# A change to a kernel

A Trainium2 kernel in Tile for eight cores. Each change is traced through the code before it is run; then its result is given, and at the end why.

## The inputs

From the reference program:

~~~python
D_MODEL = 1024
BATCH = 1
SEQ = 512
DEPTH = 2
HEAD_DIM = 64
N_DIFF = 4
DIFF_V = 2 * HEAD_DIM
N_FOX = 8
N_SB = 8
N_BRANCH = 3
D_FF = 2816
Q_BLOCK = 128
EPS = 1e-6
SUBLN_EPS = 1e-5
A_QK = N_DIFF * 2 * HEAD_DIM
W_A = N_DIFF * DIFF_V
W_B = N_FOX * HEAD_DIM
W_C = N_SB * HEAD_DIM
IN_SIZES = (A_QK, A_QK, W_A, W_B, W_B, W_B, N_FOX, W_C, W_C, W_C, N_BRANCH * D_MODEL)
N_IN = 9 * 512 + N_FOX + N_BRANCH * D_MODEL
kernel_name = "hybrid_diff_fox_stickbreak_macaron"
_drawn_inputs = setup_float32
def setup_float32(seed: int = 0) -> dict:
    key = jax.random.key(0)
    ks = jax.random.split(key, 24)
    f32 = jnp.float32
    def nrm(k, shape, fan_in):
        return jax.random.normal(k, shape, f32) * fan_in ** -0.5
    def gain(k, shape):
        return 1.0 + 0.05 * jax.random.normal(k, shape, f32)
    return {
        "x": jax.random.normal(ks[0], (BATCH, SEQ, D_MODEL), f32),
        "ffn1_norm": gain(ks[1], (DEPTH, D_MODEL)),
        "ffn1_w1": nrm(ks[2], (DEPTH, D_MODEL, D_FF), D_MODEL),
        "ffn1_w3": nrm(ks[3], (DEPTH, D_MODEL, D_FF), D_MODEL),
        "ffn1_w2": nrm(ks[4], (DEPTH, D_FF, D_MODEL), D_FF),
        "mix_norm": gain(ks[5], (DEPTH, D_MODEL)),
        "w_in": nrm(ks[6], (DEPTH, D_MODEL, N_IN), D_MODEL),
        "forget_bias": jax.random.uniform(ks[7], (DEPTH, N_FOX), f32, 1.0, 4.0),
        "diff_lq1": 0.1 * jax.random.normal(ks[8], (DEPTH, HEAD_DIM), f32),
        "diff_lk1": 0.1 * jax.random.normal(ks[9], (DEPTH, HEAD_DIM), f32),
        "diff_lq2": 0.1 * jax.random.normal(ks[10], (DEPTH, HEAD_DIM), f32),
        "diff_lk2": 0.1 * jax.random.normal(ks[11], (DEPTH, HEAD_DIM), f32),
        "diff_subln": gain(ks[12], (DEPTH, DIFF_V)),
        "proj_a": nrm(ks[13], (DEPTH, W_A, D_MODEL), W_A),
        "proj_b": nrm(ks[14], (DEPTH, W_B, D_MODEL), W_B),
        "proj_c": nrm(ks[15], (DEPTH, W_C, D_MODEL), W_C),
        "w_out": nrm(ks[16], (DEPTH, D_MODEL, D_MODEL), D_MODEL),
        "ffn2_norm": gain(ks[17], (DEPTH, D_MODEL)),
        "ffn2_w1": nrm(ks[18], (DEPTH, D_MODEL, D_FF), D_MODEL),
        "ffn2_w3": nrm(ks[19], (DEPTH, D_MODEL, D_FF), D_MODEL),
        "ffn2_w2": nrm(ks[20], (DEPTH, D_FF, D_MODEL), D_FF),
        "final_norm": gain(ks[21], (D_MODEL,)),
    }
def setup_float32(seed=0):
    import zlib
    import numpy as np
    out = dict(_drawn_inputs(seed))
    spreads = {}
    factors = {'diff_lq1': 3.531, 'diff_lk2': 3.203}
    for name, (base, spread) in spreads.items():
        noise = np.random.default_rng([zlib.crc32(name.encode()), seed]).standard_normal(out[name].shape)
        drawn = base * np.exp(spread * noise) if base else spread * noise
        out[name] = __import__('jax').numpy.asarray(drawn.astype(out[name].dtype))
    for name, factor in factors.items():
        out[name] = (out[name] * factor).astype(out[name].dtype)
    return out
def setup_inputs():
    return {k: jnp.asarray(v).astype(jnp.bfloat16) for k, v in setup_float32(0).items()}
~~~

## The kernel

This version passes the check below.

~~~python
import math
import concourse.bass as bass
from concourse import mybir
BF = mybir.dt.bfloat16
F32 = mybir.dt.float32
I32 = mybir.dt.int32
OP = mybir.AluOpType
AF = mybir.ActivationFunctionType
AX = mybir.AxisListType
G = [list(range(8))]
ALL8 = ("core_a", "core_b", "hbm")
NEG = -1.0e30
NCH = 4
P = 128
HS = 352
DEPTH = 2
SET_SILU = "silu_and_others"
SET_EXP = "natural_log_exp_and_others"
def input_shard_spec():
    spec = {}
    for f in ("ffn1", "ffn2"):
        spec[f + "_w1"] = (None, None, ALL8)
        spec[f + "_w3"] = (None, None, ALL8)
        spec[f + "_w2"] = (None, ALL8, None)
    for p in ("proj_a", "proj_b", "proj_c"):
        spec[p] = (None, None, ALL8)
    spec["w_out"] = (None, ALL8, None)
    return spec
class Step:
    def __init__(self, eng, dur, deps=(), after=None, lat=0.2, bank=None, n=0, tab=None):
        self.eng, self.dur, self.deps, self.after, self.lat = eng, dur, deps, after, lat
        self.bank, self.n, self.tab = bank, n, tab
class Planner:
    TABLE = 1.3
    KEEP = 2.0
    def __init__(self, banks, load_table):
        self.tab, self.load_table = None, load_table
        self.engine, self.events, self.threads = {}, {}, []
        self.banks = {k: [0.0] * n for k, n in banks.items()}
        self.held, self.now = {k: 0 for k in banks}, 0.0
    def add(self, prio, gen):
        step = next(gen, None)
        if step is not None:
            self.threads.append([prio, gen, step, 0.0])
    def start(self, th):
        step, ready = th[2], th[3]
        if step.after is not None:
            ready = max(step.after, default=0.0)
        for d in step.deps:
            if isinstance(d, float):
                ready = max(ready, d)
            elif d not in self.events:
                return None
            else:
                ready = max(ready, self.events[d])
        if step.n:
            avail = sorted(self.banks[step.bank])
            if len(avail) < step.n:
                return None
            ready = max(ready, avail[step.n - 1])
        t = max(ready, self.engine.get(step.eng, 0.0))
        return t + self.KEEP if step.tab and step.tab != self.tab else t
    def run(self):
        while self.threads:
            best = None
            for th in self.threads:
                t = self.start(th)
                if t is not None and (best is None or (t, th[0]) < best[0]):
                    best = ((t, th[0]), th)
            assert best is not None, "no step can be placed: %s" % [(th[0], th[2].eng, th[2].deps) for th in self.threads]
            (t, _), th = best
            step = th[2]
            if step.n:
                held = self.banks[step.bank]
                held.sort()
                del held[: step.n]
            if step.tab and step.tab != self.tab:
                self.load_table(step.tab)
                self.tab = step.tab
                t += self.TABLE - self.KEEP
            self.now = t
            self.engine[step.eng] = t + step.dur
            self.fin = th[3] = t + step.dur + step.lat
            try:
                th[2] = th[1].send(self.fin)
            except StopIteration:
                self.threads.remove(th)
class Kernel:
    def __init__(self, tc, ins, outs, pool, cpool, psum, pid):
        self.tc, self.nc, self.ins, self.outs = tc, tc.nc, ins, outs
        self.pool, self.cpool, self.psum = pool, cpool, psum
        self.pid = pid
        self.head = pid // 2
        self.half = pid % 2
    def free(self, bank, n=1):
        self.plan.banks[bank].extend([self.plan.fin] * n)
    def set(self, *key):
        self.plan.events[key] = self.plan.fin
    def bank(self, dtype=F32):
        return self.psum.tile([P, 512], dtype, tag="b", bufs=6, name="b")
    def small(self, n=128, dtype=F32):
        return self.psum.tile([P, n], dtype, tag="n", bufs=2, name="n")
    def load_x(self):
        nc, x = self.nc, self.ins["x"]
        xb = self.cpool.tile([P, NCH, P], BF, name="xb")
        flat = x[0].rearrange("(c r t) (b f) -> r (t b) c f", c=NCH, r=8, b=8)
        nc.sync.dma_start(out=xb[:], in_=flat[bass.ds(self.pid, 1)].rearrange("o p c f -> (o p) c f"))
        self.h = self.cpool.tile([P, NCH, P], F32, name="h")
        self.xb = xb
    def consts(self):
        nc, cp = self.nc, self.cpool
        self.ident = cp.tile([P, P], BF, name="ident")
        nc.gpsimd.memset(self.ident[:], 1.0)
        nc.gpsimd.affine_select(out=self.ident[:], in_=self.ident[:], compare_op=OP.is_equal, fill=0.0, base=0, pattern=[[-1, P]], channel_multiplier=1)
        self.bd = cp.tile([P, P], F32, name="bd")
        nc.gpsimd.memset(self.bd[:], 1.0 / 1024.0)
        v = self.bd[:].rearrange("p (t b) -> p t b", b=8)
        nc.gpsimd.affine_select(out=v, in_=v, compare_op=OP.is_ge, fill=0.0, base=0, pattern=[[-8, 16], [0, 8]], channel_multiplier=1)
        nc.gpsimd.affine_select(out=v, in_=v, compare_op=OP.is_ge, fill=0.0, base=7, pattern=[[8, 16], [0, 8]], channel_multiplier=-1)
        self.gm = {}
        self.load_gain("ffn1_norm")
    def load_gain(self, name):
        nc = self.nc
        src = self.ins[name]
        n = 2 if len(src.shape) == 2 else 1
        src = src[:, :] if n == 2 else src[:].unsqueeze(0)
        t = self.cpool.tile([P, n, P], BF, name=f"g_{name}")
        g = src.rearrange("l (b f) -> b l f", b=8)
        for l in range(n):
            nc.scalar.dma_start(out=t[:, l, :], in_=g[:, l, :].unsqueeze(0).broadcast_to([16, 8, P]))
            self.gm[name, l if n == 2 else None] = t[:, l, :]
    def consts2(self):
        nc, cp, ins = self.nc, self.cpool, self.ins
        gp = nc.gpsimd
        self.negtri = cp.tile([P, P], BF, name="negtri")
        gp.memset(self.negtri[:], -1.0)
        gp.affine_select(out=self.negtri[:], in_=self.negtri[:], compare_op=OP.is_ge, fill=0.0, base=0, pattern=[[-1, P]], channel_multiplier=1)
        self.negone = cp.tile([P, P], BF, name="negone")
        gp.memset(self.negone[:], -1.0)
        self.one = cp.tile([P, P], BF, name="one")
        gp.memset(self.one[:], 1.0)
        self.tri32 = cp.tile([P, P], F32, name="tri32")
        gp.memset(self.tri32[:], 1.0)
        gp.affine_select(out=self.tri32[:], in_=self.tri32[:], compare_op=OP.is_ge, fill=0.0, base=0, pattern=[[1, P]], channel_multiplier=-1)
        self.mqk = cp.tile([P, P], BF, name="mqk")
        gp.memset(self.mqk[:], 0.0)
        gp.affine_select(out=self.mqk[:], in_=self.mqk[:], compare_op=OP.is_ge, fill=NEG, base=0, pattern=[[-1, P]], channel_multiplier=1)
        self.mkq = cp.tile([P, P], BF, name="mkq")
        gp.memset(self.mkq[:], 0.0)
        gp.affine_select(out=self.mkq[:], in_=self.mkq[:], compare_op=OP.is_gt, fill=NEG, base=0, pattern=[[1, P]], channel_multiplier=-1)
        self.sel = cp.tile([P, 2, 64], BF, name="sel")
        for s in range(2):
            gp.tensor_copy(self.sel[:, s, :], self.ident[:, bass.ds(self.half * 64, 64)])
        slopes = cp.tile([P, 4], F32, name="slopes")
        for h in range(4):
            gp.memset(slopes[:, h : h + 1], 2.0 ** (-8.0 * (h + 1) / 4))
        self.slope = cp.tile([P, 1], F32, name="slope")
        gp.tensor_copy(self.slope[:], slopes[:, bass.ds(self.head, 1)])
        self.pos = cp.tile([P, 384], BF, name="pos")
        gp.memset(self.pos[:], 0.0)
        self.pf = cp.tile([P, 384], F32, name="pf")
        gp.iota(self.pf[:].rearrange("p (a b) -> p a b", a=3), pattern=[[128, 3], [0, 128]], base=-384, channel_multiplier=0, allow_small_or_imprecise_dtypes=True)
        self.pl = cp.tile([P, 384], F32, name="pl")
        gp.iota(self.pl[:].rearrange("p (a b) -> p a b", a=3), pattern=[[0, 3], [1, 128]], base=0, channel_multiplier=0, allow_small_or_imprecise_dtypes=True)
        self.eps_sub = cp.tile([P, 1], F32, name="eps_sub")
        gp.memset(self.eps_sub[:], 1e-5)
        self.qf, self.qs, self.qd = [], [], []
        for i in range(2):
            a = cp.tile([P, P], BF, name=f"qf{i}")
            gp.memset(a[64:128, :], 0.0)
            gp.memset(a[64:65, :], -1.0)
            gp.memset(a[96:97, :], -1.0)
            self.qf.append(a)
            b = cp.tile([P, P], BF, name=f"qs{i}")
            gp.memset(b[0:64, :], 0.0)
            self.qs.append(b)
            d = cp.tile([P, P], BF, name=f"qd{i}")
            gp.memset(d[0:64, 64:128], 0.0)
            gp.memset(d[64:128, 0:64], 0.0)
            self.qd.append(d)
        self.kf = cp.tile([P, 512], BF, name="kf")
        gp.memset(self.kf[64:128, :], 0.0)
        self.ks = cp.tile([P, 512], BF, name="ks")
        gp.memset(self.ks[0:64, :], 0.0)
        self.kd = cp.tile([P, 512], BF, name="kd")
        self.vd = cp.tile([P, NCH, P], BF, name="vd")
        self.vfs = cp.tile([P, NCH, P], BF, name="vfs")
    def consts3(self):
        nc, cp, ins = self.nc, self.cpool, self.ins
        gp = nc.gpsimd
        vec = {}
        for nm in ("diff_lq1", "diff_lk1", "diff_lq2", "diff_lk2"):
            vec[nm] = cp.tile([P, 2, 64], BF, name=nm)
            nc.scalar.dma_start(out=vec[nm][:].rearrange("p l f -> p (l f)"), in_=ins[nm][:, :].flatten().unsqueeze(0).broadcast_to([P, 128]))
        gb = cp.tile([P, 2], BF, name="subb")
        for l in range(DEPTH):
            nc.scalar.dma_start(out=gb[:, l : l + 1], in_=ins["diff_subln"][l : l + 1, :].rearrange("o d -> d o"))
        fb = cp.tile([P, 16], BF, name="fb")
        nc.scalar.dma_start(out=fb[:], in_=ins["forget_bias"][:, :].flatten().unsqueeze(0).broadcast_to([P, 16]))
        for nm in ("mix_norm", "ffn2_norm", "final_norm"):
            self.load_gain(nm)
        self.lamc, self.subg, self.fb = [], [], []
        self.eye64 = cp.tile([P, 64], BF, name="eye64")
        self.mdf = cp.tile([P, P], BF, name="mdf")
        yield Step("DVE", 0.1, after=[14.0])
        nc.vector.tensor_tensor(self.eye64[:], self.ident[:, 0:64], self.ident[:, 64:128], OP.add)
        yield Step("DVE", 0.7)
        nc.vector.tensor_scalar(self.pos[0:1, :], self.pf[0:1, :], self.slope[0:1, :], None, OP.mult)
        nc.vector.tensor_scalar(self.pos[32:33, :], self.pl[32:33, :], self.slope[32:33, :], None, OP.mult)
        yield Step("DVE", 0.3)
        nc.vector.scalar_tensor_tensor(self.mdf[:], self.pl[:, 0:128], self.slope[:], self.mqk[:], OP.mult, OP.add)
        pr = cp.tile([P, 2, 2, 64], F32, name="lamp")
        s = cp.tile([P, 4], F32, name="lams")
        yield Step("DVE", 0.8)
        nc.vector.tensor_tensor(pr[:, :, 0, :], vec["diff_lq1"][:], vec["diff_lk1"][:], OP.mult)
        nc.vector.tensor_tensor(pr[:, :, 1, :], vec["diff_lq2"][:], vec["diff_lk2"][:], OP.mult)
        nc.vector.reduce_sum(s[:], pr[:].rearrange("p l i f -> p (l i) f"), axis=AX.X)
        for l in range(DEPTH):
            lam_init = 0.8 - 0.6 * math.exp(-0.3 * l)
            g = cp.tile([P, 1], F32, name=f"subg{l}")
            nc.vector.tensor_scalar(g[:], gb[:, l : l + 1], 1.0 - lam_init, None, OP.mult)
            self.subg.append(g)
            f32b = cp.tile([P, 1], F32, name=f"fbo{l}")
            gp.tensor_copy(f32b[:], fb[:, bass.ds(self.pid + l * 8, 1)])
            self.fb.append(f32b)
            w = cp.tile([P, 1], F32, name=f"lamc{l}")
            gp.memset(w[0:64, :], 1.0)
            self.lamc.append(w)
        e = cp.tile([P, 4], F32, name="lame")
        yield Step("ACT", 0.1, deps=[("mix", 0, 0)], tab=SET_EXP)
        nc.scalar.activation(e[:], s[:], AF.Exp)
        yield Step("DVE", 0.2)
        for l in range(DEPTH):
            lam_init = 0.8 - 0.6 * math.exp(-0.3 * l)
            nc.vector.scalar_tensor_tensor(self.lamc[l][64:128, :], e[64:128, 2 * l + 1 : 2 * l + 2], -lam_init, e[64:128, 2 * l : 2 * l + 1], OP.add, OP.subtract)
        self.set("consts")
    def ffn_loads(self, name, l):
        nc, cp, ins = self.nc, self.cpool, self.ins
        slot = {("ffn1", 0): 0, ("ffn2", 0): 1, ("ffn1", 1): 2, ("ffn2", 1): 0}[name, l]
        if slot not in self.wset:
            w1 = cp.tile([P, 8, 384], BF, name=f"w1_{slot}")
            w3 = cp.tile([P, 8, 384], BF, name=f"w3_{slot}")
            w2 = cp.tile([P, 3, 1024], BF, name=f"w2_{slot}")
            for t in (w1, w3):
                nc.vector.memset(t[:, :, HS:384], 0.0)
            nc.vector.memset(w2[96:128, 2, :], 0.0)
            self.wset[slot] = (w1, w3, w2)
        w1, w3, w2 = self.wset[slot]
        s2 = ins[name + "_w2"][l]
        out = []
        for t, nm in ((w1, "_w1"), (w3, "_w3")):
            src = ins[name + nm][l].rearrange("(k p) n -> p k n", p=P)
            for q in range(4):
                out.append((0.55, t[:, 2 * q : 2 * q + 2, 0:HS], src[:, 2 * q : 2 * q + 2, :]))
        for m in range(2):
            out.append((0.8, w2[:, m, :], s2[m * P : m * P + P, :]))
        out.append((0.6, w2[0:96, 2, :], s2[256:352, :]))
        return (w1, w3, w2), out
    def mix_loads(self, l):
        nc, cp, ins = self.nc, self.cpool, self.ins
        w = cp.tile([P, 8, 1160], BF, name=f"win{l}")
        src = ins["w_in"][l].rearrange("(k p) n -> p k n", p=P)
        out = []
        def ld(dst, n, base, idx, step):
            for q in range(0, 8, 4):
                out.append((n / 176, w[:, q : q + 4, dst : dst + n], src[:, q : q + 4, bass.ds(idx * step + base, n)]))
        ld(384, 64, 2048, self.pid, 64)
        ld(448, 64, 3592, self.pid, 64)
        ld(256, 64, 1536, self.pid, 64)
        ld(320, 64, 3080, self.pid, 64)
        ld(128, 128, 512, self.head, 128)
        ld(0, 128, 0, self.head, 128)
        ld(896, 128, 1024, self.head, 128)
        ld(1024, 64, 2560, self.pid, 64)
        ld(1088, 64, 4104, self.pid, 64)
        out.append((0.45, w[:, :, 1152:1160], src[:, :, 3072:3080]))
        for g in range(3):
            ld(512 + g * 128, 128, 4616 + g * 1024, self.pid, 128)
        pa = cp.tile([P, 4, P], BF, name=f"pa{l}")
        out.append((0.73, pa[:], ins["proj_a"][l].rearrange("(h p) n -> p h n", p=P)))
        pb = cp.tile([P, 8, P], BF, name=f"pb{l}")
        self.pads.append(pb[64:128])
        out.append((0.73, pb[0:64], ins["proj_b"][l].rearrange("(h p) n -> p h n", p=64)))
        pc = cp.tile([P, 8, P], BF, name=f"pc{l}")
        self.pads.append(pc[0:64])
        out.append((0.73, pc[64:128], ins["proj_c"][l].rearrange("(h p) n -> p h n", p=64)))
        wo = cp.tile([P, 1024], BF, name=f"wo{l}")
        out.append((0.8, wo[:], ins["w_out"][l]))
        return (w, pa, pb, pc, wo), out
    def loader(self):
        slot = 11.0
        for gap, deps, key, loads in self.loads:
            for dur, dst, src in loads:
                yield Step("SP", 0.05, after=[slot], deps=deps)
                slot = max(slot, self.plan.now) + dur * gap
                ins = self.nc.sync.dma_start(out=dst, in_=src)
                if self.last_pe is not None:
                    info = mybir.DependencyInfo(mybir.DependencyClass.Sync, mybir.DependencyReason.DATA)
                    self.tc.add_manual_dep(ins.ins, self.last_pe.ins.name, info, reason="load pacing")
            self.plan.events[("w",) + key] = self.plan.now + 2.0
    def mm(self, *args, **kw):
        self.last_pe = self.nc.tensor.matmul(*args, **kw)
    def allgather(self, dst, src, c):
        with self.tc.collective(replica_groups=G, shared_outs=[dst], sems=1, stream=f"c{c}") as cc:
            inc = cc.remote_dma_broadcast_einops(dst, src, remote_sem=cc.sems[0], repeat="R p f -> S p R f")
            cc.wait_inc(cc.sems[0], inc, acquire=[dst])
    def reduce_scatter(self, dst, src, c):
        with self.tc.collective(replica_groups=G, shared_outs=[dst], shared_ins=[src], sems=1, stream=f"c{c}") as cc:
            inc = cc.remote_dma_broadcast_einops(dst, src, remote_sem=cc.sems[0], reduce="R (S t) (b f) -> S (t b) f", op=OP.add, sizes={"b": 8})
            cc.wait_inc(cc.sems[0], inc, acquire=[dst], acquire_for_writing=[src])
    def rsqrt(self, ps, n):
        nc, pool = self.nc, self.pool
        v = lambda nm: pool.tile([P, n], F32, tag=nm, bufs=4, name=nm)
        x, y, t, a, b, r = (v(nm) for nm in ("nx", "ny", "nt", "na", "nb", "nr"))
        yield Step("DVE", 0.07)
        nc.vector.tensor_scalar(x[:], ps[:], 1e-6, None, OP.add)
        self.free("n")
        yield Step("DVE", 0.07, lat=0.12)
        nc.vector.tensor_scalar(y[:].bitcast(I32), x[:].bitcast(I32), -0.5, 1597463007.0, OP.mult, OP.add)
        yield Step("DVE", 0.19, lat=0.12)
        if n == 1:
            nc.vector.tensor_scalar(t[:], y[:], y[:], x[:], OP.mult, OP.mult)
        else:
            nc.vector.tensor_tensor(t[:], y[:], y[:], OP.mult)
            nc.vector.tensor_tensor(t[:], t[:], x[:], OP.mult)
        yield Step("DVE", 0.07, lat=0.12)
        nc.vector.tensor_scalar(a[:], t[:], -5.0 / 16, 21.0 / 16, OP.mult, OP.add)
        yield Step("DVE", 0.13, lat=0.12)
        if n == 1:
            nc.vector.tensor_scalar(b[:], a[:], t[:], -35.0 / 16, OP.mult, OP.add)
        else:
            nc.vector.tensor_tensor(b[:], a[:], t[:], OP.mult)
            nc.vector.tensor_scalar(b[:], b[:], -35.0 / 16, None, OP.add)
        yield Step("DVE", 0.13, lat=0.12)
        if n == 1:
            nc.vector.tensor_scalar(r[:], b[:], t[:], 35.0 / 16, OP.mult, OP.add)
        else:
            nc.vector.tensor_tensor(r[:], b[:], t[:], OP.mult)
            nc.vector.tensor_scalar(r[:], r[:], 35.0 / 16, None, OP.add)
        return y, r
    def norm(self, c, gain):
        nc, pool = self.nc, self.pool
        h = self.h[:, c, :]
        f0 = self.plan.fin
        sq = pool.tile([P, P], F32, tag="sq", bufs=2, name="sq")
        ss = pool.tile([P, 1], F32, tag="ss", bufs=4, name="ss")
        f1 = yield Step("ACT", 0.3)
        nc.scalar.activation(sq[:], h, AF.Square, accum_out=ss[:])
        hg = pool.tile([P, P], F32, tag="hg", bufs=4, name="hg")
        yield Step("DVE", 0.2, after=[f0])
        nc.vector.tensor_tensor(hg[:], h, gain, OP.mult)
        yield Step("PE", 0.1, after=[f1], lat=0.3, bank="n", n=1)
        ps = self.small(1)
        self.mm(ps[:], self.bd[:], ss[:], start=True, stop=True)
        y, r = yield from self.rsqrt(ps, 1)
        u = pool.tile([P, P], BF, tag="un", bufs=3, name="un")
        yield Step("DVE", 0.26)
        nc.vector.tensor_scalar(u[:], hg[:], y[:], r[:], OP.mult, OP.mult)
        return u
    def first_norm(self):
        nc, pool = self.nc, self.pool
        gain = self.gm["ffn1_norm", 0]
        sq = pool.tile([P, P], F32, tag="sq", bufs=2, name="sq")
        ss = pool.tile([P, NCH], F32, tag="ss0", bufs=1, name="ss0")
        hg = pool.tile([P, NCH, P], F32, tag="hg0", bufs=1, name="hg0")
        yield Step("ACT", 1.3, after=[3.0])
        for c in range(NCH):
            nc.scalar.activation(sq[:], self.xb[:, c, :], AF.Square, accum_out=ss[:, c : c + 1])
        yield Step("DVE", 0.8, after=[3.0])
        for c in range(NCH):
            nc.vector.tensor_tensor(hg[:, c, :], self.xb[:, c, :], gain, OP.mult)
        yield Step("PE", 0.1, lat=0.3, bank="n", n=1)
        ps = self.small(NCH)
        nc.tensor.matmul(ps[:], self.bd[:], ss[:], start=True, stop=True)
        y, r = yield from self.rsqrt(ps, NCH)
        m = pool.tile([P, NCH, P], BF, tag="um0", bufs=1, name="um0")
        u = pool.tile([P, NCH, P], BF, tag="u0", bufs=1, name="u0")
        for lo, n in ((0, 1), (1, 3)):
            yield Step("DVE", 0.26 * n)
            for c in range(lo, lo + n):
                nc.vector.tensor_scalar(u[:, c, :], hg[:, c, :], y[:, c : c + 1], r[:, c : c + 1], OP.mult, OP.mult)
            yield Step("PE", 0.1 * n, bank="b", n=1)
            ps = self.bank(BF)
            for c in range(n):
                nc.tensor.transpose(ps[:, c * P : c * P + P], u[:, lo + c, :], self.ident[:])
            yield Step("DVE", 0.1 * n)
            nc.vector.tensor_copy(m[:, lo : lo + n, :].rearrange("p c f -> p (c f)"), ps[:, 0 : n * P])
            self.free("b")
            yield Step("POOL", 0.8, lat=1.8 + 0.7 * (n - 1))
            uT = pool.tile([P, 8, n, P], BF, tag=f"uTa{lo}", bufs=1, name=f"uTa{lo}")
            self.allgather(uT[:].rearrange("p r c f -> p r (c f)"), m[:, lo : lo + n, :].rearrange("p c f -> p (c f)"), lo)
            for c in range(n):
                self.uT["ffn1", 0, lo + c] = uT[:, :, c, :].rearrange("p r (t b) -> p r t b", b=8)
                self.set("ffn1", 0, lo + c)
        yield Step("DVE", 0.4)
        nc.vector.tensor_copy(self.h[:], self.xb[:])
        yield Step("POOL", 4.0)
        for t in self.pads:
            nc.gpsimd.memset(t, 0.0)
    def spread(self, c, u, key):
        nc, pool = self.nc, self.pool
        yield Step("PE", 0.1, bank="n", n=1)
        ps = self.small(P, BF)
        nc.tensor.transpose(ps[:], u[:], self.ident[:])
        m = pool.tile([P, P], BF, tag="um", bufs=4, name="um")
        yield Step("DVE", 0.15)
        nc.vector.tensor_copy(m[:], ps[:])
        self.free("n")
        yield Step("POOL", 0.8, lat=1.8)
        uT = pool.tile([P, 8, P], BF, tag=f"uT{c}", bufs=1, name=f"uT{c}")
        self.allgather(uT[:], m[:], c)
        self.uT[(*key, c)] = uT[:].rearrange("p r (t b) -> p (r t) b", b=8)
        self.set(*key, c)
    def partial_out(self, c, mm, d, coef):
        nc, pool = self.nc, self.pool
        y = pool.tile([P, 1024], BF, tag=f"y{c}", bufs=1, name=f"y{c}")
        fin = []
        for n in range(2):
            f = yield Step("PE", d, after=fin[-1:] and [self.plan.fin - 0.2] or None, bank="b", n=1)
            ps = self.bank()
            mm(ps, slice(n * 512, n * 512 + 512))
            pe = f
            if n == 0:
                g = yield Step("DVE", 0.6)
                nc.vector.tensor_copy(y[:, 0:512], ps[:])
            else:
                g = yield Step("ACT", 0.5)
                nc.scalar.copy(y[:, 512:1024], ps[:])
            self.free("b")
            fin.append(g)
            self.plan.fin = pe
        yield Step("POOL", 0.8, after=fin, lat=2.6)
        rs = pool.tile([P, P], BF, tag=f"rs{c}", bufs=1, name=f"rs{c}")
        self.reduce_scatter(rs[:], y[:], c)
        yield Step("DVE", 0.2)
        nc.vector.scalar_tensor_tensor(self.h[:, c, :], rs[:], coef, self.h[:, c, :], OP.mult, OP.add)
    def handover(self, c, gain, l, key):
        u = yield from self.norm(c, self.gm[gain, l])
        if key is not None:
            yield from self.spread(c, u, key)
            return
        yield Step("POOL", 0.8, lat=1.8)
        every = self.pool.tile([P, 8, P], BF, tag=f"uT{c}", bufs=1, name=f"fin{c}")
        self.allgather(every[:], u[:], c)
        dst = self.outs[0][0].rearrange("(c r t) (b f) -> c (t b) r f", c=NCH, r=8, b=8)
        yield Step("SP", 0.1)
        self.nc.sync.dma_start(out=dst[c], in_=every[:])
    def ffn(self, key, l, c, nxt):
        nc, pool = self.nc, self.pool
        w1, w3, w2 = self.W[key, l]
        yield Step("PE", 1.6, deps=[(key, l, c), ("w", key, l)], bank="b", n=1)
        uT = self.uT[key, l, c]
        col = (lambda k: uT[:, :, :, k]) if len(uT.shape) == 4 else (lambda k: uT[:, :, k])
        pa = self.bank()
        for m in range(3):
            for k in range(8):
                self.mm(pa[:, m * P : m * P + P], w1[:, k, m * P : m * P + P], col(k), start=(k == 0), stop=(k == 7))
        f0 = self.plan.fin
        f1 = yield Step("PE", 1.6, after=[f0 - 0.2], bank="b", n=1)
        pb = self.bank()
        for m in range(3):
            for k in range(8):
                self.mm(pb[:, m * P : m * P + P], w3[:, k, m * P : m * P + P], col(k), start=(k == 0), stop=(k == 7))
        sa = pool.tile([P, 384], BF, tag="sa", bufs=2, name="sa")
        f2 = yield Step("ACT", 0.4, after=[f0], tab=SET_SILU)
        nc.scalar.activation(sa[:], pa[:, 0:384], AF.Silu)
        self.free("b")
        hid = pool.tile([P, 3, P], BF, tag="hid", bufs=2, name="hid")
        yield Step("DVE", 0.5, after=[f1, f2])
        nc.vector.tensor_tensor(hid[:].rearrange("p m t -> p (m t)"), sa[:], pb[:, 0:384], OP.mult)
        self.free("b")
        def mm(ps, cols):
            for m in range(3):
                self.mm(ps[:], hid[:, m, :], w2[:, m, cols], start=(m == 0), stop=(m == 2))
        yield from self.partial_out(c, mm, 0.8, 0.5)
        yield from self.handover(c, *nxt)
    def qkv(self, c, l):
        nc, pool = self.nc, self.pool
        w = self.W["mix", l][0]
        kc = slice(c * P, c * P + P)
        par = c % 2
        def proj(ps, cols, rhs):
            for k in range(8):
                self.mm(ps, w[:, k, cols], rhs(k), start=(k == 0), stop=(k == 7))
        deps = [("mix", l, c), ("w", "mix", l)]
        if c >= 2:
            deps.append(("qdone", l, c - 2))
        if l:
            deps.extend(("att", l - 1, k) for k in range(NCH))
        f = yield Step("PE", 1.1, deps=deps, bank="b", n=1)
        uT = self.uT["mix", l, c]
        full = lambda k: uT[:, :, k]
        own = lambda k: uT[:, bass.ds(self.half * 64, 64), k]
        b1 = self.bank()
        proj(b1[:, 0:128], slice(384, 512), full)
        proj(b1[:, 128:256], slice(256, 384), full)
        pe = f - 0.2
        e1 = yield Step("ACT", 0.4, after=[f])
        nc.scalar.copy(self.kf[0:64, kc], b1[0:64, 0:128])
        nc.scalar.mul(self.qf[par][0:64, :], b1[0:64, 128:256], 0.125)
        e2 = yield Step("DVE", 0.45, after=[f])
        nc.vector.tensor_copy(self.ks[64:128, kc], b1[64:128, 0:128])
        nc.vector.tensor_scalar(self.qs[par][64:128, :], b1[64:128, 128:256], 0.125, None, OP.mult)
        self.plan.fin = max(e1, e2)
        self.free("b")
        self.set("qs", l, c)
        f = yield Step("PE", 1.05, after=[pe], bank="b", n=1)
        pe = f - 0.2
        b3 = self.bank()
        for k in range(8):
            self.mm(b3[:, 0:264], uT[:, :, k], w[:, k, 896:1160], start=(k == 0), stop=(k == 7))
        t = lambda nm, n=1: pool.tile([P, n], F32, tag=nm, bufs=2, name=nm)
        fx, fa, fe, fl, fm, lf = t("fx"), t("fa"), t("fe"), t("fl"), t("fm"), t("lf", P)
        g = yield Step("DVE", 0.35, after=[f])
        nc.vector.tensor_scalar(fx[:], b3[:, bass.ds(self.pid + 256, 1)], self.fb[l][:], None, OP.add)
        nc.vector.tensor_scalar(fa[:], fx[:], -1.0, fx[:], OP.mult, OP.min)
        g = yield Step("ACT", 0.25, tab=SET_EXP)
        nc.scalar.activation(fe[:], fa[:], AF.Exp)
        nc.scalar.activation(fl[:], fe[:], AF.Ln, bias=1.0)
        v1 = yield Step("ACT", 0.2, after=[f])
        nc.scalar.copy(self.vd[:, c, :], b3[:, 0:128])
        v2 = yield Step("DVE", 0.2, after=[f])
        nc.vector.tensor_copy(self.vfs[:, c, :], b3[:, 128:256])
        self.plan.fin = max(v1, v2)
        self.free("b")
        self.set("v", l, c)
        f = yield Step("PE", 0.8, after=[pe], bank="b", n=1)
        b2 = self.bank()
        proj(b2[:, 0:128], slice(128, 256), full)
        proj(b2[:, 128:192], slice(0, 128), own)
        e2 = yield Step("DVE", 0.3, after=[g])
        nc.vector.tensor_scalar(fm[:], fx[:], 0.0, fl[:], OP.min, OP.subtract)
        nc.vector.tensor_copy(lf[:], fm[:].broadcast_to([P, P]))
        e4 = yield Step("DVE", 0.2, after=[f])
        nc.vector.tensor_copy(self.kd[:, kc], b2[:, 0:128])
        e3 = yield Step("ACT", 0.25, after=[f])
        nc.scalar.mul(self.qd[par][0:64, 0:64], b2[0:64, 128:192], 0.125)
        nc.scalar.mul(self.qd[par][64:128, 64:128], b2[64:128, 128:192], 0.125)
        self.plan.fin = max(e3, e4)
        self.free("b")
        self.set("qd", l, c)
        deps = [("carry", l, c - 1)] if c else []
        yield Step("PE", 0.3, after=[e2], deps=deps, bank="n", n=1)
        cs = self.small(P)
        self.mm(cs[:], lf[:], self.tri32[:], start=True, stop=True)
        cc = pool.tile([P, P], F32, tag="cc", bufs=3, name="cc")
        ch = pool.tile([P, P], BF, tag="ch", bufs=2, name="ch")
        yield Step("DVE", 0.25)
        if c == 0:
            nc.vector.tensor_copy(cc[64:128, :], cs[64:128, :])
        else:
            nc.vector.tensor_scalar(cc[64:128, :], cs[64:128, :], self.carry[64:128, 127:128], None, OP.add)
        self.carry = cc
        self.free("n")
        self.set("carry", l, c)
        yield Step("DVE", 0.15)
        nc.vector.tensor_copy(ch[64:128, :], cc[64:128, :])
        yield Step("DVE", 0.3)
        nc.vector.tensor_copy(self.kf[64:65, kc], ch[64:65, :])
        nc.vector.tensor_tensor(self.kf[96:97, kc], cc[96:97, :], ch[96:97, :], OP.subtract)
        self.set("qf", l, c)
    def gates(self, c, l):
        nc, pool = self.nc, self.pool
        w = self.W["mix", l][0]
        yield Step("PE", 1.6, deps=[("mix", l, c), ("qd", l, c)], bank="b", n=1)
        uT = self.uT["mix", l, c]
        ps = self.bank()
        for g in range(3):
            for k in range(8):
                self.mm(ps[:, g * P : g * P + P], w[:, k, 512 + g * P : 640 + g * P], uT[:, :, k], start=(k == 0), stop=(k == 7))
        raw = pool.tile([P, 384], F32, tag=f"gr{c}", bufs=1, name=f"gr{c}")
        yield Step("ACT", 0.45, tab=SET_EXP)
        nc.scalar.activation(raw[:], ps[:, 0:384], AF.Exp, scale=-1.0)
        self.free("b")
        yield Step("ACT", 0.45, tab=SET_EXP)
        nc.scalar.activation(raw[:], raw[:], AF.Ln, bias=1.0)
        yield Step("ACT", 0.45, tab=SET_EXP)
        nc.scalar.activation(raw[:], raw[:], AF.Exp, scale=-1.0)
        self.gt[c] = raw
        self.set("gate", l, c)
    def stick(self, c, l):
        nc, pool = self.nc, self.pool
        n, par, W = c + 1, c % 2, c * P + P
        kc = slice(c * P, W)
        f = yield Step("PE", 0.066 * (n + 1), deps=[("qs", l, c)], bank="b", n=1)
        z = self.bank()
        for b in range(n):
            self.mm(z[:, b * P : b * P + P], self.ks[:, b * P : b * P + P], self.qs[par][:], start=(b == 0), stop=(b != c), skip_group_check=True)
        self.mm(z[:, kc], self.ident[:], self.mkq[:], start=False, stop=True, skip_group_check=True)
        az = pool.tile([P, 512], F32, tag="az", bufs=2, name="az")
        d = 0.1 + W / 1200
        yield Step("ACT", d)
        nc.scalar.activation(az[:, 0:W], z[:, 0:W], AF.Abs)
        yield Step("ACT", d + 0.05, tab=SET_EXP)
        nc.scalar.activation(az[:, 0:W], az[:, 0:W], AF.Exp, scale=-1.0)
        yield Step("ACT", d + 0.05, tab=SET_EXP)
        nc.scalar.activation(az[:, 0:W], az[:, 0:W], AF.Ln, bias=1.0)
        sp = pool.tile([P, 512], BF, tag="sp", bufs=2, name="sp")
        yield Step("DVE", 0.07 + W / 960)
        nc.vector.scalar_tensor_tensor(sp[:, 0:W], z[:, 0:W], 0.0, az[:, 0:W], OP.max, OP.add)
        yield Step("PE", 0.066 * (n * (n + 1) // 2))
        for b in range(n):
            self.mm(z[:, b * P : b * P + P], self.negtri[:], sp[:, b * P : b * P + P], start=False, stop=(b == c), skip_group_check=True)
            for b2 in range(b + 1, n):
                self.mm(z[:, b * P : b * P + P], self.negone[:], sp[:, b2 * P : b2 * P + P], start=False, stop=(b2 == c), skip_group_check=True)
        wst = pool.tile([P, 512], BF, tag="wst", bufs=2, name="wst")
        yield Step("ACT", d, tab=SET_EXP)
        nc.scalar.activation(wst[:, 0:W], z[:, 0:W], AF.Exp)
        yield Step("PE", 0.066 * n, deps=[("v", l, c)])
        for b in range(n):
            self.mm(z[:, 0:128], self.vfs[:, b, :], wst[:, b * P : b * P + P], start=(b == 0), stop=(b == c))
        yield Step("DVE", 0.2, deps=[("oT", l, c)])
        nc.vector.tensor_copy(self.oT[c][64:128, 64:192], z[64:128, 0:128])
        self.free("b")
        self.set("o3", l, c)
    def soft(self, s, nm, W):
        nc, pool = self.nc, self.pool
        t = lambda nm, n_=1, dt=F32: pool.tile([P, n_], dt, tag=nm, bufs=2, name=nm)
        mx, p, sm, rs = t("mx" + nm), t("p" + nm, 512, BF), t("sm" + nm), t("ri" + nm)
        yield Step("DVE", 0.07 + W / 960)
        nc.vector.tensor_reduce(mx[:], s[:, 0:W], axis=AX.X, op=OP.max, negate=True)
        yield Step("ACT", 0.25 + W / 1200, tab=SET_EXP)
        nc.scalar.activation(p[:, 0:W], s[:, 0:W], AF.Exp, bias=mx[:], accum_out=sm[:])
        yield Step("DVE", 0.08)
        nc.vector.reciprocal(rs[:], sm[:])
        return p, rs
    def fox(self, c, l):
        nc, pool = self.nc, self.pool
        n, par, W = c + 1, c % 2, c * P + P
        kc = slice(c * P, W)
        yield Step("PE", 0.066 * (n + 1), deps=[("qf", l, c)], bank="b", n=1)
        sf = self.bank()
        self.mm(sf[:, 0:W], self.qf[par][:], self.kf[:, 0:W], start=True, stop=False)
        self.mm(sf[:, kc], self.ident[:], self.mqk[:], start=False, stop=True)
        pf, rf = yield from self.soft(sf, "f", W)
        df = pool.tile([P, P], BF, tag="df", bufs=2, name="df")
        yield Step("DVE", 0.15)
        nc.vector.tensor_scalar(df[:], self.ident[:], rf[:], None, OP.mult)
        yield Step("PE", 0.066 * n)
        for b in range(n):
            self.mm(sf[:, b * P : b * P + P], pf[:, b * P : b * P + P], df[:], start=True, stop=True)
        pft = pool.tile([P, 512], BF, tag="pft", bufs=2, name="pft")
        yield Step("DVE", 0.07 + W / 960)
        nc.vector.tensor_copy(pft[:, 0:W], sf[:, 0:W])
        yield Step("PE", 0.066 * n, deps=[("v", l, c)])
        for b in range(n):
            self.mm(sf[:, 0:128], self.vfs[:, b, :], pft[:, b * P : b * P + P], start=(b == 0), stop=(b == c))
        yield Step("DVE", 0.2, deps=[("oT", l, c)])
        nc.vector.tensor_copy(self.oT[c][0:64, 64:192], sf[0:64, 0:128])
        self.free("b")
        self.set("o2", l, c)
    def diff(self, c, l):
        nc, pool = self.nc, self.pool
        n, par, W = c + 1, c % 2, c * P + P
        kc = slice(c * P, W)
        t = lambda nm, n_=1, dt=F32: pool.tile([P, n_], dt, tag=nm, bufs=2, name=nm)
        yield Step("PE", 0.066 * (2 * n), deps=[("qd", l, c), ("consts",)], bank="b", n=1)
        self.oT[c] = pool.tile([P, 192], BF, tag=f"oT{c}", bufs=1, name=f"oT{c}")
        self.set("oT", l, c)
        sd = self.bank()
        self.mm(sd[:, 0:W], self.qd[par][:], self.kd[:, 0:W], start=True, stop=False)
        if c:
            self.mm(sd[:, 0 : c * P], self.one[:], self.pos[:, 384 - c * P : 384], start=False, stop=False)
        self.mm(sd[:, kc], self.sel[:].rearrange("p s i -> p (s i)"), self.mdf[:], start=False, stop=True)
        pd, rd = yield from self.soft(sd, "d", W)
        dd = t("dd", 64, BF)
        yield Step("DVE", 0.2)
        nc.vector.tensor_scalar(dd[:], self.eye64[:], rd[:], self.lamc[l][:], OP.mult, OP.mult)
        yield Step("PE", 0.033 * n)
        for b in range(n):
            self.mm(sd[:, b * 64 : b * 64 + 64], pd[:, b * P : b * P + P], dd[:], start=True, stop=True)
        pdt = t("pdt", 256, BF)
        yield Step("DVE", 0.07 + n / 15)
        nc.vector.tensor_copy(pdt[:, 0 : n * 64], sd[:, 0 : n * 64])
        yield Step("PE", 0.033 * n, deps=[("v", l, c)])
        od = sd[:, 256:320]
        for b in range(n):
            self.mm(od, self.vd[:, b, :], pdt[:, b * 64 : b * 64 + 64], start=(b == 0), stop=(b == c))
        sq = t("osq", 64, BF)
        yield Step("ACT", 0.15)
        nc.scalar.activation(sq[:], od, AF.Square)
        yield Step("PE", 0.05, bank="n", n=1)
        ms = self.small(64)
        self.mm(ms[:], self.one[:], sq[:], start=True, stop=True)
        ln, rs = t("oln", 64), t("ors", 64)
        yield Step("ACT", 0.3, tab=SET_EXP)
        nc.scalar.activation(ln[:], ms[:], AF.Ln, scale=1.0 / 128, bias=self.eps_sub[:])
        nc.scalar.activation(rs[:], ln[:], AF.Exp, scale=-0.5)
        self.free("n")
        yield Step("DVE", 0.2)
        nc.vector.scalar_tensor_tensor(self.oT[c][:, 0:64], od, self.subg[l][:], rs[:], OP.mult, OP.mult)
        self.free("b")
        self.set("o1", l, c)
    def mix_out(self, c, l):
        nc, pool = self.nc, self.pool
        w, pa, pb, pc, wo = self.W["mix", l]
        yield Step("POOL", 0.8, deps=[("o1", l, c), ("o2", l, c), ("o3", l, c)], lat=2.0)
        self.set("att", l, c)
        self.set("qdone", l, c)
        self.plan.events["att", l, c] = self.plan.now
        self.plan.events["qdone", l, c] = self.plan.now
        oA = pool.tile([P, 8, 192], BF, tag=f"oA{c}", bufs=1, name=f"oA{c}")
        self.allgather(oA[:], self.oT[c][:], c)
        yield Step("PE", 1.35, bank="b", n=1)
        ps = self.bank()
        for e in range(2):
            for h in range(4):
                self.mm(ps[:, e * 64 : e * 64 + 64], pa[:, h, :], oA[:, 2 * h + e, 0:64], start=(h == 0), stop=(h == 3))
        for r in range(8):
            self.mm(ps[:, 128:256], pb[:, r, :], oA[:, r, 64:192], start=(r == 0), stop=(r == 7))
        for r in range(8):
            self.mm(ps[:, 256:384], pc[:, r, :], oA[:, r, 64:192], start=(r == 0), stop=(r == 7))
        g = pool.tile([P, 384], F32, tag="gm", bufs=2, name="gm")
        yield Step("DVE", 0.5, deps=[("gate", l, c)])
        nc.vector.tensor_tensor(g[:], self.gt[c][:], ps[:, 0:384], OP.mult)
        self.free("b")
        s = pool.tile([P, P], F32, tag="gs", bufs=2, name="gs")
        yield Step("DVE", 0.2)
        nc.vector.tensor_tensor(s[:], g[:, 0:128], g[:, 128:256], OP.add)
        m = pool.tile([P, P], BF, tag="mT", bufs=2, name="mT")
        yield Step("DVE", 0.2)
        nc.vector.tensor_tensor(m[:], s[:], g[:, 256:384], OP.add)
        def mm(ps2, cols):
            self.mm(ps2[:], m[:], wo[:, cols], start=True, stop=True)
        yield from self.partial_out(c, mm, 0.27, 1.0)
        yield from self.handover(c, "ffn2_norm", l, ("ffn2", l))
    def run(self):
        nc = self.nc
        self.last_pe = None
        self.plan = Planner({"b": 6, "n": 2}, self.nc.scalar.preload_act_table_set)
        self.uT, self.W, self.wset, self.gt, self.oT = {}, {}, {}, [None] * NCH, [None] * NCH
        self.loads = []
        def queue(gap, deps, key, got):
            self.W[key], loads = got
            self.loads.append((gap, deps, key, loads))
        self.pads = []
        first, second = [("mix", 0, 3)], [("mix", 1, 3)]
        queue(1.0, [], ("ffn1", 0), self.ffn_loads("ffn1", 0))
        queue(1.1, [], ("mix", 0), self.mix_loads(0))
        queue(1.3, first, ("ffn2", 0), self.ffn_loads("ffn2", 0))
        queue(1.3, first, ("ffn1", 1), self.ffn_loads("ffn1", 1))
        queue(1.3, first, ("mix", 1), self.mix_loads(1))
        queue(1.5, second, ("ffn2", 1), self.ffn_loads("ffn2", 1))
        ET = mybir.EngineType
        with self.tc.manual_schedule(engines={ET.PE, ET.DVE, ET.Activation, ET.Pool, ET.SP}):
            self.load_x()
            self.consts()
            for _, dst, src in self.loads.pop(0)[3]:
                nc.sync.dma_start(out=dst, in_=src)
            self.plan.events["w", "ffn1", 0] = 8.0
            self.consts2()
            add = self.plan.add
            add((0,), self.first_norm())
            self.plan.run()
            add((9,), self.loader())
            add((5,), self.consts3())
            for l in range(DEPTH):
                for c in range(NCH):
                    s = l * 10
                    add((s + 1, c), self.ffn("ffn1", l, c, ("mix_norm", l, ("mix", l))))
                    add((s + 2, c, 1), self.qkv(c, l))
                    add((s + 2, c, 0, 0), self.diff(c, l))
                    add((s + 2, c, 0, 1), self.stick(c, l))
                    add((s + 2, c, 0, 2), self.fox(c, l))
                    add((s + 3, c, 0), self.gates(c, l))
                    add((s + 3, c, 1), self.mix_out(c, l))
                    last = ("ffn1_norm", l + 1, ("ffn1", l + 1)) if l + 1 < DEPTH else ("final_norm", None, None)
                    add((s + 4, c), self.ffn("ffn2", l, c, last))
            self.plan.run()
def kernel(tc, ins, outs):
    nc = tc.nc
    pid = nc.partition_id()
    with tc.sbuf_pool(name="work", bufs=2) as pool, tc.sbuf_pool(name="const", bufs=1) as cpool, tc.psum_pool(name="ps", bufs=1) as psum:
        Kernel(tc, ins, outs, pool, cpool, psum, pid).run()
~~~

## The check

Each version is built for the chip and then run in the instruction-level simulator with its race detector on. The run must end, and the outputs must be finite and agree with the reference within bounds. A version can fail by a data race, a semaphore race, a deadlock, NaN or inf, wrong values, a read of memory that it has not written, or a refusal by the build. The simulator fills memory that was never written with NaN and refuses most reads of bytes that still belong to an earlier tile. Tile gives a tile its slot at its first write; tiles of one tag take their slots in the order in which the code first writes them, while other ready work may be reordered; a deadlock over slots is found when the kernel is built.

## Change 1, to the kernel above

~~~diff
--- before.py
+++ after.py
@@ -274,6 +274,7 @@
         ld(1024, 64, 2560, self.pid, 64)
         ld(1088, 64, 4104, self.pid, 64)
         out.append((0.45, w[:, :, 1152:1160], src[:, :, 3072:3080]))
+        qkv, out = out, []
         for g in range(3):
             ld(512 + g * 128, 128, 4616 + g * 1024, self.pid, 128)
         pa = cp.tile([P, 4, P], BF, name=f"pa{l}")
@@ -286,7 +287,7 @@
         out.append((0.73, pc[64:128], ins["proj_c"][l].rearrange("(h p) n -> p h n", p=64)))
         wo = cp.tile([P, 1024], BF, name=f"wo{l}")
         out.append((0.8, wo[:], ins["w_out"][l]))
-        return (w, pa, pb, pc, wo), out
+        return (w, pa, pb, pc, wo), qkv, out
     def loader(self):
         slot = 11.0
         for gap, deps, key, loads in self.loads:
@@ -406,7 +407,7 @@
         yield Step("DVE", 0.15)
         nc.vector.tensor_copy(m[:], ps[:])
         self.free("n")
-        yield Step("POOL", 0.8, lat=1.8)
+        yield Step("POOL", 1.2, lat=1.5)
         uT = pool.tile([P, 8, P], BF, tag=f"uT{c}", bufs=1, name=f"uT{c}")
         self.allgather(uT[:], m[:], c)
         self.uT[(*key, c)] = uT[:].rearrange("p r (t b) -> p (r t) b", b=8)
@@ -429,7 +430,7 @@
             self.free("b")
             fin.append(g)
             self.plan.fin = pe
-        yield Step("POOL", 0.8, after=fin, lat=2.6)
+        yield Step("POOL", 1.3, after=fin, lat=2.2)
         rs = pool.tile([P, P], BF, tag=f"rs{c}", bufs=1, name=f"rs{c}")
         self.reduce_scatter(rs[:], y[:], c)
         yield Step("DVE", 0.2)
@@ -439,7 +440,7 @@
         if key is not None:
             yield from self.spread(c, u, key)
             return
-        yield Step("POOL", 0.8, lat=1.8)
+        yield Step("POOL", 1.2, lat=1.5)
         every = self.pool.tile([P, 8, P], BF, tag=f"uT{c}", bufs=1, name=f"fin{c}")
         self.allgather(every[:], u[:], c)
         dst = self.outs[0][0].rearrange("(c r t) (b f) -> c (t b) r f", c=NCH, r=8, b=8)
@@ -562,7 +563,7 @@
     def gates(self, c, l):
         nc, pool = self.nc, self.pool
         w = self.W["mix", l][0]
-        yield Step("PE", 1.6, deps=[("mix", l, c), ("qd", l, c)], bank="b", n=1)
+        yield Step("PE", 1.6, deps=[("mix", l, c), ("qd", l, c), ("w", "gate", l)], bank="b", n=1)
         uT = self.uT["mix", l, c]
         ps = self.bank()
         for g in range(3):
@@ -736,10 +737,13 @@
         self.pads = []
         first, second = [("mix", 0, 3)], [("mix", 1, 3)]
         queue(1.0, [], ("ffn1", 0), self.ffn_loads("ffn1", 0))
-        queue(1.1, [], ("mix", 0), self.mix_loads(0))
-        queue(1.3, first, ("ffn2", 0), self.ffn_loads("ffn2", 0))
-        queue(1.3, first, ("ffn1", 1), self.ffn_loads("ffn1", 1))
-        queue(1.3, first, ("mix", 1), self.mix_loads(1))
+        mix = [self.mix_loads(l) for l in range(DEPTH)]
+        queue(1.05, [], ("mix", 0), mix[0][:2])
+        queue(1.15, first, ("gate", 0), mix[0][::2])
+        queue(1.2, first, ("ffn2", 0), self.ffn_loads("ffn2", 0))
+        queue(1.4, first, ("ffn1", 1), self.ffn_loads("ffn1", 1))
+        queue(1.6, first, ("mix", 1), mix[1][:2])
+        queue(2.0, first, ("gate", 1), mix[1][::2])
         queue(1.5, second, ("ffn2", 1), self.ffn_loads("ffn2", 1))
         ET = mybir.EngineType
         with self.tc.manual_schedule(engines={ET.PE, ET.DVE, ET.Activation, ET.Pool, ET.SP}):
~~~

### Trace

1. The diff, hunk by hunk.
- `mix_loads`: `qkv, out = out, []` cuts the load list after `w[:, :, 1152:1160]`. The gate columns 512:896 of `w`, then `pa`, `pb`, `pc` and `wo`, go in a second list, and three values are returned.
- `spread`, `partial_out`, `handover`: planner numbers of the POOL steps change (0.8/1.8 to 1.2/1.5, 0.8/2.6 to 1.3/2.2). No buffer changes.
- `gates`: the PE step also waits for the planner event `("w", "gate", l)`.
- `run`: `mix_loads` is called for both layers first; the queue becomes mix 0, gate 0, ffn2 0, ffn1 1, mix 1, gate 1, ffn2 1 with new gaps. Gate 0 carries `first`, that is `("mix", 0, 3)`.

2. Does `ld` still append to the old list after the rebinding? `ld` closes over the variable `out`, not its value, so the three gate calls reach the new list. The first list holds 9 `ld` calls of two loads each plus one, 19 loads; the second holds 6 + 4 = 10. `mix[0][:2]` is (tiles, qkv) and `mix[0][::2]` is (tiles, out), so `self.W[key], loads = got` unpacks both. `self.W["mix", l]` is still the five tiles. This closes.

3. Does the popped first list remain ffn1 of layer 0? `queue(1.0, [], ("ffn1", 0), ...)` still comes first, and `self.loads.pop(0)[3]` takes it. `self.pads` still gets pb0, pc0, pb1, pc1 before `first_norm` clears them. No tile is added or enlarged, so space is unchanged.

4. Can the planner stall on the new event? `("w", "gate", 0)` is set by `loader` after ten loads that wait for `("mix", 0, 3)`. That event comes from ffn1 chunk 3, which needs only ffn1 weights. Gate 1 also waits for `("mix", 0, 3)`, already set by then. ffn2 of layer 1 waits for `("mix", 1, 3)`, which needs ffn2 0 and ffn1 1, both queued earlier, and layer 0's mixing. No cycle.

5. Who reads the second list's bytes, and behind what?
- `w[:, k, 512 + g * P ...]`: only `gates`, now behind `("w", "gate", l)`. Closed.
- `wo`: `partial_out` of `mix_out`, whose thread first passes `yield Step("DVE", 0.5, deps=[("gate", l, c)])`; `("gate", l, c)` is set by `gates`. Closed.
- `pa`, `pb`, `pc`: the matmuls after `yield Step("PE", 1.35, bank="b", n=1)`. That step has no deps. The one before it waits for `o1`, `o2`, `o3` only.

Formerly `o1..o3` implied `("w", "mix", l)`, and that event came after all loads, `pa`, `pb` and `pc` included. Now `("w", "mix", l)` covers the 19 loads only. The `gate` wait sits one step after the matmuls, so it protects nothing here.

6. Does the planner's order happen to emit the loads first anyway? Estimate for layer 0.
- `first_norm`: chunk 0's gather event falls near 9.5, chunks 1 to 3 near 15.5; POOL is then taken to about 20.1 by the pad memsets.
- ffn1 chunk 0 starts on PE near 10.8 and its partial sums end near 20.3. The reduce-scatter starts near 21.2 and ends near 24.7; norm and spread follow before `("mix", 0, 0)`.
- The PE costs about 4.8 per chunk. Chunk 3's partial sums end near 33. Evacuation, POOL 1.3 + 2.2, norm, and POOL 1.2 + 1.5 put `("mix", 0, 3)` near 44.

7. Loader from there: mix 0 loads ran from 11.0 with 9.17 × 1.05 = 9.6, so they were emitted by about 20.2 and their event is near 22. Gate 0 starts near 44. Six gate loads take 128/176 × 1.15 = 0.84 each, 5.0 in all. So `pa` is emitted near 49, `pb` near 49.8, `pc` near 50.7, `wo` near 51.5, and the event is near 53.5.

8. `mix_out(0, 0)`: qkv of chunk 0 waits for `("mix", 0, 0)`, lets chunk 3's partial sums pass, and gives `qd`, then `qf`. `diff` adds about 4.3, `fox` about 3.3, `stick` ends sooner. With engine contention `o1..o3` likely stand near 40 to 42. POOL 0.8 + 2.0 makes the PE step ready near 43 to 45. qkv of chunk 3 may hold the PE from 44 to about 47, by priority (2, 3, 1) over (3, 0, 1). The step would then be placed near 47 to 48, before `pa` at 49 and before `pc` at 50.7.

9. What happens at that point? The matmul on `pa[:, h, :]` is traced while `pa` has had no write at all: only its load writes it, and that DMA is traced later. Tile derives dependencies from what was traced, so the later load is ordered after the read, not before it. `pb[0:64]` and `pc[64:128]` have the same gap; their pad halves only were written. Tile gives a slot at the first write, so `pa` does not even own bytes yet.

10. Is layer 1 exposed too? Its loads run near 58.6 after ffn2 0, 68 after ffn1 1, 82.5 after mix 1, and `pc` falls near 94. Layer 1's attention of chunk 0 likely ends about then or later, so it may be safe there; layer 0 comes first regardless.

11. Do the changed POOL durations or the pacing create a hazard? They alter only the planner's order; `allgather` and `reduce_scatter` are unchanged, and the tags `uT{c}`, `rs{c}`, `y{c}` keep one writer per step. The pacing edge goes from an already traced matmul to a later DMA, so it cannot form a cycle.

12. Weighing: the single fault is that `mix_out` reads `pa`, `pb` and `pc` with no event covering their loads. The time estimate puts the read a few units before the loads, a margin that bank shortage or DVE contention could consume. The forecast is a read of memory never written, first on `pa` in layer 0, chunk 0; a pass remains possible if the attention of chunk 0 is slower than estimated.

Verdict before the run: it reads memory that it has not written, or goes out of bounds (chance of passing: 30 in 100).

### Result

The version read memory that it had not written, or went out of bounds.

~~~text
concourse.bass_interp.WorkerFailure: Worker process crashed during simulation: 1 (exit code 1), 2 (exit code 1), 3 (exit code 1), 4 (exit code 1), 5 (exit code 1), 6 (exit code 1), 7 (exit code 1), 8 (exit code 1)
Worker 1 raised RuntimeError: Attempt to read data for sbuf tensor pc0_119 (id: 12) accessed memory that's partially uninitialized
(The other workers' errors are in this exception's `raised`, and on stderr.)
~~~

## Trying a fix

Step 5 found it. `pc0_119` is layer 0's `pc`: rows 0 to 63 were cleared as a pad, rows 64 to 127 await their load. The matmul on `pc[:, r, :]` needs `("w", "gate", l)` on its own PE step, where one wait also covers `pa` and `pb`.

~~~diff
--- before.py
+++ after.py
@@ -703,5 +703,5 @@
         oA = pool.tile([P, 8, 192], BF, tag=f"oA{c}", bufs=1, name=f"oA{c}")
         self.allgather(oA[:], self.oT[c][:], c)
-        yield Step("PE", 1.35, bank="b", n=1)
+        yield Step("PE", 1.35, deps=[("w", "gate", l)], bank="b", n=1)
         ps = self.bank()
         for e in range(2):
~~~

The loader sets the event after tracing all ten loads, so every matmul on `pa`, `pb` and `pc` is traced later, in both layers. No cycle appears: gate 0 waits only for `("mix", 0, 3)`, and `att` and `qdone` are set before this step, which takes its bank only when placed. The remaining risk is the shifted order exposing a race or a slot deadlock; tiles and counts are unchanged, so a pass is likely. Chance of passing: 91 in 100.

The patched version passed the check.

The run confirms that the wait closes the read; on a chip the patched version was not run. It cures the fault. The one event asks for slightly more than the projections read: the planner now also places them behind the load of `wo`, the last of the list. The gate columns stand before `pa` in the list, so a wait for `pc` alone would already follow them. The split lists stay. No other place needs mending. The new gaps and POOL durations passed with the rest and are not proven alone.

## Why change 1 failed

Tile orders accesses as they are traced, so a load traced after a read waits for that read. Before the change `o1`, `o2` and `o3` implied `("w", "mix", l)`, which followed all the loads. The rule comes from the code and Tile's tracing; the message confirms the read. On a chip (not run) the matmul would take whatever SBUF held there, so the values would be wrong.

The trace in hindsight. The forecast was right about the kind of failure. Step 5 decided it, and it holds.

Step 8, "before `pa` at 49", and step 9, "`pa` has had no write at all" and "the same gap" for `pb`, are likely false. The `pa` and `pb` matmuls come earlier on the PE and were not reported, so their loads were likely already traced. Step 12, "first on `pa`", is false: the message names `pc0`.

Step 10 is false in its times. From the trace's own 44, gate 0 ends at 52.5, ffn2 0 at 60.4 ("58.6"), ffn1 1 at 69.6 ("68"), mix 1 at 84.3 ("82.5"), and `pc` of layer 1 is emitted near 96 ("94").

The result settles the doubt about the margin in layer 0. Whether layer 1 was exposed stays untested; the patched version guards it too. Steps 6 to 8 rested on estimated times. Step 8 leaves out that qkv of chunk 3 also waits for `("qdone", l, c - 2)`, which chunk 1's `mix_out` sets, so `("mix", 0, 3)` alone does not let it take the PE at 44.

To carry over. When a load list is split and its ready event with it, list every reader of each moved tile and check that the new event, or one implying it, stands at or before the step that traces the reader's first read of the tile, not one step later in the same thread.
